# A change to a kernel

A Trainium2 kernel in raw Bass. Each change is traced through the code before it is run; then its result is given, and at the end why.

## The inputs

From the reference program:

~~~python
D_MODEL = 2048
BATCH = 1
SEQ = 256
DEPTH = 2
N_A = DEPTH // 2
N_B = DEPTH - N_A
DIFF_HEADS = 16
DIFF_HEAD_DIM = D_MODEL // DIFF_HEADS // 2
DIFF_V_DIM = 2 * DIFF_HEAD_DIM
SB_HEADS = 16
SB_HEAD_DIM = D_MODEL // SB_HEADS
D_FF = -(-8 * D_MODEL // (3 * 256)) * 256
N_BUCKETS = 32
MAX_DISTANCE = 128
Q_BLOCK = 128
RMS_EPS = 1e-5
kernel_name = "yoco_diff_stickbreaking_trunk"
_drawn_inputs = setup_inputs
def setup_inputs(seed: int = 0) -> dict:
    key = jax.random.key(seed)
    ks = jax.random.split(key, 20)
    D, F = D_MODEL, D_FF
    f32 = jnp.float32
    def w(k, shape, fan_in):
        return jax.random.normal(k, shape, f32) * (fan_in ** -0.5)
    def gain(k, shape):
        return 1.0 + 0.02 * jax.random.normal(k, shape, f32)
    return {
        "x": jax.random.normal(ks[0], (BATCH, SEQ, D), f32),
        "rel_bias": 0.5 * jax.random.normal(ks[1], (N_BUCKETS, DIFF_HEADS), f32),
        "attn_norm_g": gain(ks[2], (DEPTH, D)),
        "ffn_norm_g": gain(ks[3], (DEPTH, D)),
        "diff_w_qkv": w(ks[4], (N_A, D, 3 * D), D),
        "diff_w_o": w(ks[5], (N_A, D, D), D),
        "diff_lambda_q1": 0.1 * jax.random.normal(ks[6], (N_A, DIFF_HEAD_DIM), f32),
        "diff_lambda_k1": 0.1 * jax.random.normal(ks[7], (N_A, DIFF_HEAD_DIM), f32),
        "diff_lambda_q2": 0.1 * jax.random.normal(ks[8], (N_A, DIFF_HEAD_DIM), f32),
        "diff_lambda_k2": 0.1 * jax.random.normal(ks[9], (N_A, DIFF_HEAD_DIM), f32),
        "diff_subln_g": gain(ks[10], (N_A, DIFF_V_DIM)),
        "kv_norm_g": gain(ks[11], (D,)),
        "sb_w_kv": w(ks[12], (D, 2 * D), D),
        "sb_w_q": w(ks[13], (N_B, D, D), D),
        "sb_w_o": w(ks[14], (N_B, D, D), D),
        "ffn_w_gate": w(ks[15], (DEPTH, D, F), D),
        "ffn_w_up": w(ks[16], (DEPTH, D, F), D),
        "ffn_w_down": w(ks[17], (DEPTH, F, D), F),
        "final_norm_g": gain(ks[18], (D,)),
    }
def setup_inputs(seed=0):
    import zlib
    import numpy as np
    out = dict(_drawn_inputs(seed))
    spreads = {}
    factors = {'ffn_norm_g': 3.427,
     'diff_lambda_q1': 2.866,
     'diff_lambda_k2': 8.0,
     'diff_subln_g': 3.328,
     'kv_norm_g': 18.65,
     'final_norm_g': 8.072}
    for name, (base, spread) in spreads.items():
        noise = np.random.default_rng([zlib.crc32(name.encode()), seed]).standard_normal(out[name].shape)
        drawn = base * np.exp(spread * noise) if base else spread * noise
        out[name] = __import__('jax').numpy.asarray(drawn.astype(out[name].dtype))
    for name, factor in factors.items():
        out[name] = (out[name] * factor).astype(out[name].dtype)
    return out
~~~

## The kernel

This version passes the check below. Parts that the changes do not touch are left out, as marked.

~~~python
from collections import namedtuple
from contextlib import ExitStack
import numpy as np
import concourse.bass as bass
from concourse import mybir
F32 = mybir.dt.float32
F32R = mybir.dt.float32r
ALU = mybir.AluOpType
ACT = mybir.ActivationFunctionType
P = 128
D = 2048
S = 256
DEPTH = 2
HEADS = 16
HALF_DIM = 64
D_FF = 5632
EPS = 1e-5
LAMBDA_INIT = 0.2
N_BUCKETS, MAX_DISTANCE = 32, 128
MASKED = -1e30
XT = D // P
CHUNKS = (16, 16, 12)
assert sum(CHUNKS) * P == D_FF
FULL, SHORT = 16, 12
HEAD_UNITS = 3 * HEADS
O_BASE = HEAD_UNITS
FFN_BASE = O_BASE + XT
GU_BASE, DOWN_BASE = [], []
# ... lines 29 to 33 left out
UNITS_PER_LAYER = _u
FULL_PER_LAYER = UNITS_PER_LAYER - XT
SLOTS = 4
TOK = S // P
Unit = namedtuple("Unit", "n slot lap")
def unit(base, per_group, g, off):
    return Unit(base + per_group * g + off, off % SLOTS,
                base // SLOTS + per_group // SLOTS * g + off // SLOTS)
def wait(eng, sem, value):
    if not (isinstance(value, int) and value <= 0):
        eng.wait_ge(sem, value)
def stand_alone(eng):
    eng.nop(nofuse=True)
def for_groups(eng, n, body, peel_first=False, peel_last=False):
    lo, hi = (1 if peel_first else 0), (n - 1 if peel_last else n)
    if peel_first:
        body(0)
    if hi > lo:
        with eng.Fori(lo, hi) as g:
            body(g)
    if peel_last:
        body(n - 1)
def last_two(g, n_groups, j):
    return isinstance(g, int) and g == n_groups - 1 and j >= SLOTS - 2
X_START = XT
X_HEADS = [0, 0]
X_O = [0, 0]
X_ACT = [[0] * 3, [0] * 3]
# ... lines 62 to 64 left out
    X_HEADS[_l] = _x
    _x += XT
    X_O[_l] = _x
# ... lines 68 to 72 left out
X_DOWN0 = X_ACT[0][2] + 2 * XT
G_ATTN, G_FFN, G_KV, G_FINAL, G_SUBLN = (0, 16), (32, 48), 64, 80, 96
N_GAINS = 97
def trunk(nc, w_full, w_short, x, gains, lambdas, rel_bias, bucket_rows, bias_rows, out):
    ctx = ExitStack()
    with ctx:
        def sb(name, shape, dt=F32):
            return ctx.enter_context(nc.sbuf_tensor(name, shape, dt))
        def sem(name):
            return ctx.enter_context(nc.semaphore(name))
        raw = sb("raw", [P, SLOTS, FULL * P])
        w_hi = sb("w_hi", [P, 4, FULL * P // 2], F32R)
        w_lo = sb("w_lo", [P, 4, FULL * P // 2], F32R)
        xa = sb("xa", [P, XT, 2 * S], F32R)
# ... lines 87 to 99 left out
        gain = sb("gain", [P, N_GAINS])
        gain_sub = sb("gain_sub", [P, 1])
        eps = sb("eps", [P, 1])
        lam_in = sb("lam_in", [P, 4, HALF_DIM])
# ... lines 104 to 120 left out
        onehot = sc[0:N_BUCKETS + 1, 1, 0:3 * P]
        rows_sb = a_t[0:HEADS, :]
        bank = [ctx.enter_context(nc.psum_tensor(f"bank{i}", [P, 512], F32)) for i in range(SLOTS)]
        ps_s = [ctx.enter_context(nc.psum_tensor(f"ps_s{i}", [P, 512], F32)) for i in range(2)]
        ps_x = ctx.enter_context(nc.psum_tensor("ps_x", [P, 512], F32))
        ps_y = ctx.enter_context(nc.psum_tensor("ps_y", [P, 512], F32))
        landed = [sem(f"landed{i}") for i in range(SLOTS)]
        x_landed = sem("x_landed")
        consts_landed = sem("consts_landed")
        rows_landed = sem("rows_landed")
        rows_stored = sem("rows_stored")
        bias_landed = [sem(f"bias_landed{i}") for i in range(2)]
        out_stored = sem("out_stored")
        consts_made = sem("consts_made")
        rel_made = sem("rel_made")
        rows_full = sem("rows_full")
        rows_copied = sem("rows_copied")
        turned_in = sem("turned_in")
        h_made = sem("h_made")
# ... lines 140 to 146 left out
        x_lo = sem("x_lo")
# ... lines 148 to 187 left out
        def half(u, s):
            return (2 * u.slot + s) % 4
        def x_tile(buf, t):
            if isinstance(t, int):
                return buf[:, t, 0:S], buf[:, t, S:2 * S]
            return (buf[:, bass.ds(t, 1), 0:S].rearrange("p a s -> p (a s)"),
                    buf[:, bass.ds(t, 1), S:2 * S].rearrange("p a s -> p (a s)"))
        def h_tile(t):
            return h[:, t, :] if isinstance(t, int) else h[:, bass.ds(t, 1), :].rearrange("p a s -> p (a s)")
        def g_col(base, t):
            return gain[:, base + t:base + t + 1] if isinstance(t, int) else gain[:, bass.ds(base + t, 1)]
        def feeds(layer, section):
            if section == "o":
                return [(xa, G_FFN[layer])]
            return [(xa, G_ATTN[1]), (xb, G_KV)] if layer == 0 else []
        block = ctx.enter_context(nc.Block())
        @block.sync
        def _(sp):
            sp.dma_start(raw[:, 2, :], x[0:P, :]).then_inc(x_landed, 16)
            sp.dma_start(raw[:, 3, :], x[P:2 * P, :]).then_inc(x_landed, 16)
            sp.dma_start(gain[:, :], gains).then_inc(consts_landed, 16)
            sp.dma_start(lam_in[:, :, :], lambdas.partition_broadcast(P)).then_inc(consts_landed, 16)
            sp.dma_start(sc[0:N_BUCKETS, 0, 0:HEADS], rel_bias).then_inc(rows_landed, 16)
            sp.dma_start(onehot, bucket_rows).then_inc(rows_landed, 16)
            def load(u, row, src):
                wait(sp, lo_ready, 2 * (u.n - SLOTS) + 2)
                width = FULL * P if src is w_full else SHORT * P
                sp.dma_start(raw[:, u.slot, 0:width], src[row]).then_inc(landed[u.slot], 16)
            def load_bias(head, b):
                wait(sp, max_ready, 2 * (head - 1))
                rows = bass.AP(tensor=bias_rows.tensor, offset=head * 3 * P, ap=[[1, P], [1, S]])
                sp.dma_start(bias[:, b, :], rows).then_inc(bias_landed[b], 16)
            def head_group(g):
                for j in range(4):
                    for r in range(3):
                        u = unit(0, 12, g, 3 * j + r)
                        if isinstance(g, int) and u.n in (2, 3):
                            wait(sp, turned_in, XT // 2)
                        load(u, u.n, w_full)
                    if isinstance(g, int) and j == 0:
                        sp.wait_ge(rows_copied, 1)
                        sp.dma_start(bias_rows, rows_sb).then_inc(rows_stored, 16)
                        sp.wait_ge(rows_stored, 16)
                    load_bias(4 * g + j, j % 2)
            for_groups(sp, HEADS // 4, head_group, peel_first=True)
            for layer in range(DEPTH):
                base = layer * UNITS_PER_LAYER
                first = HEAD_UNITS if layer == 0 else 0
                def group(g, base=base + first, row=layer * FULL_PER_LAYER + first):
                    for j in range(SLOTS):
                        load(unit(base, SLOTS, g, j), row + SLOTS * g + j, w_full)
                def short_group(g, base=base + FULL_PER_LAYER, row=layer * XT):
                    for j in range(SLOTS):
                        load(unit(base, SLOTS, g, j), row + SLOTS * g + j, w_short)
                for_groups(sp, (FULL_PER_LAYER - first) // SLOTS, group)
                for_groups(sp, XT // SLOTS, short_group)
            for b in range(4):
                for t in range(TOK):
                    sp.wait_ge(y_copied, TOK * b + t + 1)
                    sp.dma_start(out[t * P:(t + 1) * P, b * 512:(b + 1) * 512],
                                 raw[:, t, b * 512:(b + 1) * 512]).then_inc(out_stored, 16)
            sp.wait_ge(out_stored, 16 * 4 * TOK)
        @block.tensor
        def _(pe):
            mm = nc.tensor.matmul
            def tile_products(b, u, i, kt, x_buf, n_half, first, last):
                s, o = i // n_half, i % n_half * P
                k = half(u, s)
                mm(bank[b][:, :], w_hi[:, k, o:o + P], x_buf[:, kt, :], start=first, stop=False)
                return mm(bank[b][:, 0:S], w_lo[:, k, o:o + P], x_buf[:, kt, 0:S], start=False, stop=last)
            def products(u, x_buf, n_tiles, x_count):
                pe_half = n_tiles // 2
                wait(pe, summed, u.n - SLOTS + 1)
                for kt in range(n_tiles):
                    if kt % pe_half == 0:
                        wait(pe, lo_ready, 2 * u.n + kt // pe_half + 1)
                    if kt == 0:
                        wait(pe, x_lo, x_count - 1)
                    if kt == n_tiles - 1:
                        wait(pe, x_lo, x_count)
                    last = tile_products(u.slot, u, kt, kt, x_buf, pe_half, kt == 0, kt == n_tiles - 1)
                    if kt % pe_half == pe_half - 1:
                        last.then_inc(used, 1)
            def norm_sum(n):
                pe.wait_ge(ssq_added, XT * (n + 1))
                wait(pe, o_ln, HEADS if n >= 1 else 0)
                wait(pe, rs_ready, n)
                mm(ps_x[:, 0:S], ones[:, :], ssq[:, :], start=True, stop=True).then_inc(norm_full, 1)
            def turn_v(i, layer):
                n = HEADS * layer + i
                pe.wait_ge(took, UNITS_PER_LAYER * layer + 3 * i + 3)
                if layer == 0:
                    wait(pe, o_copied, i)
                else:
                    wait(pe, x_lo, X_DOWN0 + i)
                for t in range(TOK):
                    last = nc.tensor.transpose(ps_y[:, t * P:(t + 1) * P], v_t[:, t * P:(t + 1) * P], ident[:, :])
                last.then_inc(v_turned, 1)
            def weigh_v(i, layer):
                n = HEADS * layer + i
                pe.wait_ge(v_copied, n + 1)
                if layer == 0:
                    pe.wait_ge(a_copied, i + 1)
                else:
                    pe.wait_ge(stick_masked, i + 1)
                mm(ps_y[:, 0:S], v_tok[:, 0:P], a_t[:, 0:S], start=True, stop=False)
                mm(ps_y[:, P:S], v_tok[:, P:2 * P], a_t[:, S:S + P], start=False, stop=True).then_inc(o_full, 1)
            def attention0(r, i):
# ... lines 296 to 312 left out
                elif r == 2:
                    if prev:
                        weigh_v(i - 1, 0)
                    if new:
                        pe.wait_ge(took, 3 * i + 2)
                        wait(pe, max_ready, 2 * i)
                        for m in range(2):
                            rows = slice(m * HALF_DIM, (m + 1) * HALF_DIM)
                            mm(ps_s[m][:, 0:P], q_t[rows, 0:P], k_t[rows, 0:P], start=True, stop=True)
                            last = mm(ps_s[m][:, P:3 * P], q_t[rows, P:S], k_t[rows, :], start=True, stop=True,
                                      skip_group_check=True)
                            last.then_inc(scores_full, 1)
            def attention1(r, i):
                new = not isinstance(i, int) or i < HEADS
# ... lines 327 to 339 left out
                        pe.wait_ge(took, UNITS_PER_LAYER + 3 * i + 2)
                        wait(pe, stick_exp, i)
                        mm(ps_s[0][:, 0:S], k_t[:, 0:P], q_t[:, :], start=True, stop=True, skip_group_check=True)
                        mm(ps_s[0][:, S:3 * P], k_t[:, P:S], q_t[:, P:S], start=False, stop=True,
                           skip_group_check=True).then_inc(scores_full, 1)
            pe.wait_ge(consts_made, 1)
            pe.wait_ge(x_landed, 16 * TOK)
            for t in range(XT):
                b = t // 2 % SLOTS
                if t % 2 == 0:
                    wait(pe, h_made, t // 2 - SLOTS + 1)
                for k in range(TOK):
                    last = nc.tensor.transpose(bank[b][:, (t % 2 * TOK + k) * P:(t % 2 * TOK + k + 1) * P],
                                               raw[:, 2 + k, t * P:(t + 1) * P], ident[:, :])
                if t % 2 == 1:
                    last.then_inc(turned_in, 1)
            pe.wait_ge(rel_made, 1)
            pe.wait_ge(rows_landed, 32)
            mm(ps_y[0:HEADS, 0:3 * P], rel_ext, onehot, start=True, stop=True).then_inc(rows_full, 1)
            pe.wait_ge(rows_copied, 1)
            pe.wait_ge(h_made, XT // 2)
            for layer in range(DEPTH):
                base = layer * UNITS_PER_LAYER
                attention = attention0 if layer == 0 else attention1
                def head_group(g):
                    for j in range(4):
                        i = 4 * g + j
                        for r in range(3):
                            kv = layer == 1 and r > 0
                            products(unit(base, 12, g, 3 * j + r), xb if kv else xa, FULL,
                                     X_START if layer == 0 else X_DOWN0)
                            if isinstance(g, int) and j == 0 and r == 0:
                                norm_sum(2 * layer)
                            attention(r, i)
                for_groups(pe, HEADS // 4, head_group, peel_first=True)
                heads_out = xb if layer == 0 else xc
                for a in range(4):
                    u = unit(base + O_BASE, SLOTS, 0, a)
                    for kk in range(4):
                        kt = 4 * a + kk
                        if kt == XT - 1:
                            if layer == 0:
                                attention(0, HEADS + 1)
                        wait(pe, x_lo, X_HEADS[layer] - XT + kt + 1)
                        if kk % 2 == 0:
                            pe.wait_ge(lo_ready, 2 * u.n + kk // 2 + 1)
# ... lines 386 to 389 left out
                        if kk % 2 == 1:
                            last.then_inc(used, 1)
                    if a < 3:
                        attention(a, HEADS)
                def o_group(g):
                    for j in range(SLOTS):
                        products(unit(base + O_BASE, SLOTS, g, j), heads_out, FULL, X_HEADS[layer])
                with pe.Fori(1, XT // SLOTS) as g:
                    o_group(g)
                for c, tiles in enumerate(CHUNKS):
                    def gu_group(g):
                        for j in range(SLOTS):
                            products(unit(base + GU_BASE[c], SLOTS, g, j), xa, FULL, X_O[layer])
                            if c == 0 and isinstance(g, int) and j == 0:
                                norm_sum(2 * layer + 1)
                    def down_group(g):
                        for j in range(SLOTS):
                            products(unit(base + DOWN_BASE[c], SLOTS, g, j), xc, tiles, X_ACT[layer][c])
                    for_groups(pe, 2 * tiles // SLOTS, gu_group, peel_first=c == 0)
                    for_groups(pe, XT // SLOTS, down_group)
            norm_sum(4)
            for t in range(XT):
# ... lines 412 to 419 left out
                if t % 4 == 3:
                    last.then_inc(y_turned, 1)
        @block.scalar
        def _(act):
            f = nc.scalar.activation
            def split(u, tiles):
                w = tiles // 2 * P
                for s in range(2):
                    if s == 0:
                        act.wait_ge(landed[u.slot], 16 * u.lap + 16)
                    wait(act, used, 2 * u.n + s - 3)
                    f(w_hi[:, half(u, s), 0:w], raw[:, u.slot, s * w:(s + 1) * w], ACT.Copy).then_inc(hi_ready, 1)
            def read_out(u, full=None):
                act.wait_ge(used, 2 * u.n + 2 if full is None else full)
                wait(act, summed, u.n - 1)
                f(tmp[:, u.slot % 2, :], bank[u.slot][:, S:2 * S], ACT.Copy).then_inc(tmp_ready, 1)
            def feed(n, dst, count):
                for d, (buf, g) in enumerate(dst):
                    stand_alone(act)
                    f(x_tile(buf, n)[0], h_tile(n), ACT.Copy, scale=g_col(g, n)).then_inc(x_hi, 1)
            def square(n, done):
                wait(act, ssq_added, done)
                stand_alone(act)
                f(sq[:, :], h_tile(n), ACT.Square).then_inc(sq_ready, 1)
            def norm_scale(n, q_scale):
                act.wait_ge(norm_full, n + 1)
                f(ssq_ln, ps_x[:, 0:S], ACT.Ln, bias=eps[:, 0:1], scale=1.0 / D).then_inc(norm_ln, 1)
                act.wait_ge(norm_ln, n + 1)
                f(rs[:, :], ssq_ln, ACT.Exp, scale=-0.5).then_inc(act_chain, 1)
                act.wait_ge(act_chain, chain_next())
                f(rs_q[:, :], rs[:, :], ACT.Copy, scale=q_scale).then_inc(rs_ready, 1)
            ssq_ln = rs_q[:, :]
            chain = [0]
            def chain_next():
                chain[0] += 1
                return chain[0]
            def attention0(r, i):
# ... lines 457 to 474 left out
                elif r == 2:
# ... lines 476 to 479 left out
                    if new:
                        for m in range(2):
                            act.wait_ge(max_ready, 2 * i + m + 1)
                            for q, cols in enumerate((slice(0, P), slice(P, 3 * P))):
                                c = 2 * m + q
                                last = f(sc[:, m, cols], sc[:, m, cols], ACT.Exp, bias=small[:, c:c + 1],
                                         accum_out=small[:, 4 + c:5 + c])
                            last.then_inc(exp_ready, 1)
            def attention1(r, i):
                new = not isinstance(i, int) or i < HEADS
                prev = not isinstance(i, int) or 1 <= i <= HEADS
                if r == 0 and prev:
                    act.wait_ge(v_turned, HEADS + i)
                    wait(act, o_full, HEADS + i - 1)
                    f(v_tok[:, :], ps_y[:, 0:S], ACT.Copy).then_inc(v_copied, 1)
                    act.wait_ge(cum_full, i)
                    f(a_t[:, :], ps_s[0][:, 0:3 * P], ACT.Exp).then_inc(stick_exp, 1)
                elif r == 2:
                    if prev:
                        act.wait_ge(o_full, HEADS + i)
                        stand_alone(act)
                        f(x_tile(xc, i - 1)[0], ps_y[:, 0:S], ACT.Copy).then_inc(x_hi, 1)
                    if new:
                        act.wait_ge(scores_full, 2 * HEADS + i + 1)
                        wait(act, cum_full, i)
                        f(sc[:, 1, :], ps_s[0][:, 0:3 * P], ACT.Abs).then_inc(sp_parts, 1)
                        act.wait_ge(sp_parts, 3 * i + 1)
                        f(sc[:, 1, :], sc[:, 1, :], ACT.Exp, scale=-1.0).then_inc(sp_parts, 1)
                        act.wait_ge(sp_parts, 3 * i + 2)
                        f(sc[:, 1, :], sc[:, 1, :], ACT.Ln, bias=1.0).then_inc(sp_parts, 1)
            act.wait_ge(consts_landed, 32)
            act.wait_ge(lam_sums, 2)
            f(lam_s[:, 2:4], lam_s[:, 0:2], ACT.Exp).then_inc(lam_exps, 1)
            f(gain_sub[:, 0:1], gain[:, G_SUBLN:G_SUBLN + 1], ACT.Copy, scale=1.0 - LAMBDA_INIT).then_inc(sub_made, 1)
            act.wait_ge(ssq_zeroed, 1)
            for t in range(XT):
                act.wait_ge(h_made, t // 2 + 1)
                feed(t, [(xa, G_ATTN[0])], t)
                square(t, t)
                if t in (3, 7):
                    split(unit(0, SLOTS, 0, t // 4), FULL)
            for layer in range(DEPTH):
                base = layer * UNITS_PER_LAYER
                attention = attention0 if layer == 0 else attention1
                def head_group(g):
                    for j in range(4):
                        for r in range(3):
                            off = 3 * j + r
                            read_out(unit(base, 12, g, off))
                            if isinstance(g, int) and off == 0:
                                norm_scale(2 * layer, (HALF_DIM if layer == 0 else P) ** -0.5)
                            split(unit(base, 12, g, off + 2), FULL)
                            attention(r, 4 * g + j)
                for_groups(act, HEADS // 4, head_group, peel_first=True)
                def residual_unit(u, n, next_tiles, dst, norm, full=None):
                    read_out(u, full)
                    if next_tiles:
                        split(Unit(u.n + 2, (u.slot + 2) % SLOTS, u.lap + (u.slot + 2) // SLOTS), next_tiles)
                    if norm is not None:
                        act.wait_ge(took, u.n + 1)
                        feed(n, dst, 0)
                        square(n, XT * norm + n)
                for a in range(3):
                    split(unit(base + O_BASE, SLOTS, 0, a + 2), FULL)
                    attention(a, HEADS)
                if layer == 0:
                    attention(0, HEADS + 1)
                    attention(1, HEADS + 1)
                split(unit(base + O_BASE, SLOTS, 1, 1), FULL)
                for n in range(4):
                    residual_unit(unit(base + O_BASE, SLOTS, 0, n), n, 0, feeds(layer, "o"), 2 * layer + 1,
                                  2 * (base + O_BASE) + 2 * SLOTS)
                with act.Fori(1, XT // SLOTS) as g:
                    for j in range(SLOTS):
                        residual_unit(unit(base + O_BASE, SLOTS, g, j), SLOTS * g + j, FULL, feeds(layer, "o"),
                                      2 * layer + 1)
                for c, tiles in enumerate(CHUNKS):
                    last_chunk = c == len(CHUNKS) - 1
                    n_groups = 2 * tiles // SLOTS
                    pairs = base // UNITS_PER_LAYER * sum(CHUNKS) + sum(CHUNKS[:c])
                    def gu_group(g):
                        for j in range(SLOTS):
                            u = unit(base + GU_BASE[c], SLOTS, g, j)
                            read_out(u)
                            if c == 0 and isinstance(g, int) and g == 0 and j == 0:
                                norm_scale(2 * layer + 1, 1.0)
                            split(unit(base + GU_BASE[c], SLOTS, g, j + 2),
                                  SHORT if last_chunk and last_two(g, n_groups, j) else FULL)
                            act.wait_ge(took, u.n + 1)
                            pair = 2 * g + j // 2
                            if j % 2 == 0:
                                f(gate_silu[:, :], gate[:, :], ACT.Silu).then_inc(silu_ready, 1)
                            else:
                                stand_alone(act)
                                f(x_tile(xc, pair)[0], hidden[:, :], ACT.Copy).then_inc(x_hi, 1)
# ... lines 575 to 577 left out
                    def down_group(g):
                        for j in range(SLOTS):
                            if not last_chunk:
                                nxt = FULL
                            elif last_two(g, n_down, j):
                                nxt = 0 if layer == DEPTH - 1 else FULL
                            else:
                                nxt = SHORT
                            residual_unit(unit(base + DOWN_BASE[c], SLOTS, g, j), SLOTS * g + j, nxt,
                                          feeds(layer, "down"), norm)
                    for_groups(act, n_down, down_group, peel_last=last_chunk)
            norm_scale(4, 1.0)
            spare = (bank + ps_s + [ps_x, ps_y])
            for b in range(4):
                act.wait_ge(y_turned, b + 1)
                for k in range(TOK):
                    f(raw[:, k, b * 512:(b + 1) * 512], spare[4 * k + b][:, :], ACT.Copy).then_inc(y_copied, 1)
        @block.vector
        def _(dve):
            v = nc.vector
            def split(u, tiles):
                w = tiles // 2 * P
                for s in range(2):
                    dve.wait_ge(hi_ready, 2 * u.n + s + 1)
                    k = half(u, s)
                    v.tensor_tensor(w_lo[:, k, 0:w], raw[:, u.slot, s * w:(s + 1) * w],
                                    w_hi[:, k, 0:w].bitcast(F32), ALU.subtract).then_inc(lo_ready, 1)
            def read_out(u):
                dve.wait_ge(tmp_ready, u.n + 1)
                wait(dve, took, u.n - 1)
                v.tensor_tensor(total[:, u.slot % 2, :], bank[u.slot][:, 0:S], tmp[:, u.slot % 2, :],
                                ALU.add).then_inc(summed, 1)
            def feed(n, dst, count):
                for d, (buf, g) in enumerate(dst):
                    hi, lo = x_tile(buf, n)
                    dve.wait_ge(x_hi, count + d + 1)
                    v.scalar_tensor_tensor(lo, h_tile(n), g_col(g, n), hi.bitcast(F32),
                                           ALU.mult, ALU.subtract).then_inc(x_lo, 1)
# ... lines 616 to 651 left out
            def biased_scores(i, b, lap):
# ... lines 653 to 656 left out
                for m in range(2):
# ... lines 658 to 661 left out
                    last = v.tensor_tensor_reduce(sc[:, m, P:3 * P], ps_s[m][:, P:3 * P], rev[:, :], 1.0, MASKED,
                                                  ALU.add, ALU.max, small[:, 15 + 2 * m:16 + 2 * m])
                    last.then_inc(bias_chain, 1)
                    dve.wait_ge(bias_chain, 2 * i + m + 1)
                    v.tensor_scalar(small[:, 2 * m:2 * m + 2], small[:, 14 + 2 * m:16 + 2 * m], -1.0, None, ALU.mult)\
                     .then_inc(max_ready, 1)
            def attention1(r, i, b=0, lap=0):
                new = not isinstance(i, int) or i < HEADS
                prev = not isinstance(i, int) or 1 <= i <= HEADS
                if r == 2:
                    if prev:
                        hi, lo = x_tile(xc, i - 1)
                        dve.wait_ge(x_hi, X_DOWN0 + i)
                        v.tensor_tensor(lo, ps_y[:, 0:S], hi.bitcast(F32), ALU.subtract).then_inc(x_lo, 1)
                    if new:
                        dve.wait_ge(sp_parts, 3 * i + 3)
                        v.scalar_tensor_tensor(sc[:, 0, :], ps_s[0][:, 0:3 * P], 0.0, sc[:, 1, :],
                                               ALU.max, ALU.add).then_inc(sp_ready, 1)
            v.memset(sc[N_BUCKETS:N_BUCKETS + 1, 0, 0:HEADS], MASKED).then_inc(rel_made, 1)
            dve.wait_ge(consts_landed, 32)
            for m in range(2):
                v.tensor_tensor_reduce(lam_in[:, 2 * m, :], lam_in[:, 2 * m, :], lam_in[:, 2 * m + 1, :], 1.0, 0.0,
                                       ALU.mult, ALU.add, lam_s[:, m:m + 1]).then_inc(lam_sums, 1)
            for t in range(XT // 2):
                dve.wait_ge(turned_in, t + 1)
                v.tensor_copy(h[:, 2 * t:2 * t + 2, :].rearrange("p a s -> p (a s)"), bank[t % SLOTS][:, :])\
                 .then_inc(h_made, 1)
                for n in (2 * t, 2 * t + 1):
                    dve.wait_ge(h_made, t + 1)
                    feed(n, [(xa, G_ATTN[0])], n)
                if t in (1, 3):
                    split(unit(0, SLOTS, 0, t // 2), FULL)
            dve.wait_ge(rows_full, 1)
            v.tensor_copy(rows_sb, ps_y[0:HEADS, 0:3 * P]).then_inc(rows_copied, 1)
            dve.wait_ge(lam_exps, 1)
            v.tensor_tensor(lam_s[:, 4:5], lam_s[:, 3:4], lam_s[:, 2:3], ALU.subtract).then_inc(lam_made, 1)
            dve.wait_ge(lam_made, 1)
            v.tensor_scalar(lam_s[:, 5:6], lam_s[:, 4:5], -LAMBDA_INIT, None, ALU.add).then_inc(lam_made, 1)
            dve.wait_ge(lam_made, 2)
            dve.wait_ge(sub_made, 1)
            for layer in range(DEPTH):
                base = layer * UNITS_PER_LAYER
                attention = attention0 if layer == 0 else attention1
                def head_group(g):
                    for j in range(4):
                        for r in range(3):
                            read_out(unit(base, 12, g, 3 * j + r))
                            split(unit(base, 12, g, 3 * j + r + 2), FULL)
                            attention(r, 4 * g + j, j % 2, 2 * g + j // 2)
                for_groups(dve, HEADS // 4, head_group, peel_first=True)
                def residual_unit(u, n, next_tiles, dst, count):
                    read_out(u)
                    if next_tiles:
                        split(Unit(u.n + 2, (u.slot + 2) % SLOTS, 0), next_tiles)
                    feed(n, dst, count)
                for a in range(3):
                    split(unit(base + O_BASE, SLOTS, 0, a + 2), FULL)
                    attention(a, HEADS)
                if layer == 0:
                    attention(0, HEADS + 1)
                    attention(1, HEADS + 1)
                split(unit(base + O_BASE, SLOTS, 1, 1), FULL)
                for n in range(4):
                    residual_unit(unit(base + O_BASE, SLOTS, 0, n), n, 0, feeds(layer, "o"), X_HEADS[layer] + n)
                with dve.Fori(1, XT // SLOTS) as g:
                    for j in range(SLOTS):
                        residual_unit(unit(base + O_BASE, SLOTS, g, j), SLOTS * g + j, FULL, feeds(layer, "o"),
                                      X_HEADS[layer] + SLOTS * g + j)
                for c, tiles in enumerate(CHUNKS):
                    last_chunk = c == len(CHUNKS) - 1
# ... lines 732 to 734 left out
                    def gu_group(g):
                        for j in range(SLOTS):
                            read_out(unit(base + GU_BASE[c], SLOTS, g, j))
                            split(unit(base + GU_BASE[c], SLOTS, g, j + 2),
                                  SHORT if last_chunk and last_two(g, n_groups, j) else FULL)
                            pair = 2 * g + j // 2
                            if j % 2 == 1:
                                hi, lo = x_tile(xc, pair)
                                dve.wait_ge(x_hi, x_before + pair + 1)
                                v.tensor_tensor(lo, hidden[:, :], hi.bitcast(F32), ALU.subtract).then_inc(x_lo, 1)
                    for_groups(dve, n_groups, gu_group, peel_last=last_chunk)
                    n_down = XT // SLOTS
                    dst = feeds(layer, "down") if last_chunk else []
                    def down_group(g):
                        for j in range(SLOTS):
                            if not last_chunk:
                                nxt = FULL
                            elif last_two(g, n_down, j):
                                nxt = 0 if layer == DEPTH - 1 else FULL
                            else:
                                nxt = SHORT
                            n = SLOTS * g + j
                            residual_unit(unit(base + DOWN_BASE[c], SLOTS, g, j), n, nxt, dst,
                                          X_ACT[layer][c] + 2 * n)
# ... lines 759 to 777 left out
            def add_square(count):
                pool.wait_ge(sq_ready, count)
                wait(pool, ssq_added, count - 1)
                p.tensor_tensor(ssq[:, :], ssq[:, :], sq[:, :], ALU.add).then_inc(ssq_added, 1)
            def clear_squares(norm):
                pool.wait_ge(norm_full, norm + 1)
                p.memset(ssq[:, :], 0.0).then_inc(ssq_zeroed, 1)
                pool.wait_ge(ssq_zeroed, norm + 2)
            for t in range(XT):
                add_square(t + 1)
            def attention0(r, i):
                prev2 = not isinstance(i, int) or i >= 2
                if r == 0 and prev2:
                    pool.wait_ge(o_rs_ready, i - 1)
                    p.tensor_tensor(o_rs[:, :], o_raw[:, :], o_rs[:, :], ALU.mult).then_inc(o_normed, 1)
            def diagonals(buf):
                stand_alone(pool)
                d = buf.rearrange("p (a b) -> p a b", a=3)[:, 0:3:2, :]
                return p.affine_select(out=d, in_=d, compare_op=ALU.is_gt, fill=0.0, base=0,
                                       pattern=[[0, 2], [1, P]], channel_multiplier=-1)
            def attention1(r, i):
                new = not isinstance(i, int) or i < HEADS
                prev = not isinstance(i, int) or 1 <= i <= HEADS
                if r == 0 and prev:
                    pool.wait_ge(stick_exp, i)
                    diagonals(a_t[:, :]).then_inc(stick_masked, 1)
                elif r == 2 and new:
                    pool.wait_ge(sp_ready, i + 1)
                    diagonals(sc[:, 0, :]).then_inc(sp_masked, 1)
# ... lines 807 to 809 left out
                def head_group(g):
                    for j in range(4):
                        i = 4 * g + j
                        for r in range(3):
                            u = unit(base, 12, g, 3 * j + r)
                            if isinstance(g, int) and j == 0 and r == 0:
                                clear_squares(2 * layer)
                                pool.wait_ge(rs_ready, 2 * layer + 1)
                            pool.wait_ge(summed, u.n + 1)
                            if r == 2:
                                wait(pool, v_turned, HEADS * layer + i)
                            else:
                                wait(pool, scores_full, 2 * i if layer == 0 else 2 * HEADS + i)
                            p.tensor_tensor((q_t, k_t, v_t)[r][:, :], total[:, u.slot % 2, :],
                                            (rs_q if r == 0 else rs)[:, :], ALU.mult).then_inc(took, 1)
                            attention(r, i)
# ... lines 826 to 830 left out
                def residual_unit(u, n, count):
                    pool.wait_ge(summed, u.n + 1)
                    p.tensor_tensor(h_tile(n), h_tile(n), total[:, u.slot % 2, :], ALU.add).then_inc(took, 1)
                    if count is not None:
                        add_square(count)
                def o_group(g):
                    for j in range(SLOTS):
                        n = SLOTS * g + j
                        residual_unit(unit(base + O_BASE, SLOTS, g, j), n, XT * (2 * layer + 1) + n + 1)
# ... lines 840 to 842 left out
                    def gu_group(g):
                        for j in range(SLOTS):
                            u = unit(base + GU_BASE[c], SLOTS, g, j)
                            if c == 0 and isinstance(g, int) and j == 0:
                                clear_squares(2 * layer + 1)
                                pool.wait_ge(rs_ready, 2 * layer + 2)
                            pair = 2 * g + j // 2
                            pool.wait_ge(summed, u.n + 1)
                            if j % 2 == 0:
                                p.tensor_tensor(gate[:, :], total[:, u.slot % 2, :], rs[:, :], ALU.mult)\
                                 .then_inc(took, 1)
                                pool.wait_ge(silu_ready, pairs + pair + 1)
                                p.tensor_tensor(gate_w[:, :], gate_silu[:, :], rs[:, :], ALU.mult)\
                                 .then_inc(w_ready, 1)
                            else:
                                pool.wait_ge(w_ready, pairs + pair + 1)
                                pool.wait_ge(x_lo, X_ACT[layer][c] - tiles + pair)
                                p.tensor_tensor(hidden[:, :], total[:, u.slot % 2, :], gate_w[:, :], ALU.mult)\
                                 .then_inc(took, 1)
                    for_groups(pool, 2 * tiles // SLOTS, gu_group, peel_first=c == 0)
                    def down_group(g):
                        for j in range(SLOTS):
                            n = SLOTS * g + j
                            residual_unit(unit(base + DOWN_BASE[c], SLOTS, g, j), n,
                                          XT * (2 * layer + 2) + n + 1 if c == len(CHUNKS) - 1 else None)
                    for_groups(pool, XT // SLOTS, down_group)
def bucket_rows_by_shape():
    rows = np.zeros((N_BUCKETS + 1, 3 * P), np.float32)
    exact = N_BUCKETS // 2
    n = np.arange(3 * P - (P - 1))
    nf = np.maximum(n, 1).astype(np.float32)
    large = exact + (np.log(nf / np.float32(exact)) / np.float32(np.log(MAX_DISTANCE / exact))
                     * np.float32(N_BUCKETS - exact)).astype(np.int32)
    bucket = np.where(n < exact, n, np.minimum(large, N_BUCKETS - 1))
    rows[bucket, n + P - 1] = 1.0
    rows[N_BUCKETS, 0:P - 1] = 1.0
    return rows
def weight_units(inputs):
    def cols(w):
        k, n = w.shape
        return w.reshape(k // P, P, n // P, P).transpose(2, 1, 0, 3)
    full = np.empty((DEPTH * FULL_PER_LAYER, P, FULL * P), np.float32)
    short = np.empty((DEPTH * XT, P, SHORT * P), np.float32)
    for layer in range(DEPTH):
# ... lines 887 to 915 left out
def kernel(**inputs):
# ... lines 917 to 919 left out
    full, short = weight_units(inputs)
    def tiles_of(g):
        return g.reshape(XT, P).T
    gains = np.concatenate([tiles_of(inputs["attn_norm_g"][0]), tiles_of(inputs["attn_norm_g"][1]),
                            tiles_of(inputs["ffn_norm_g"][0]), tiles_of(inputs["ffn_norm_g"][1]),
                            tiles_of(inputs["kv_norm_g"]), tiles_of(inputs["final_norm_g"]),
                            inputs["diff_subln_g"][0].reshape(P, 1)], axis=1)
# ... lines 927 to 934 left out
    aps = {k: nc.dram_tensor(k, v.shape, F32, kind="ExternalInput").ap() for k, v in arrays.items()}
    bias_rows = nc.dram_tensor("bias_rows", (HEADS, 3 * P), F32, kind="Internal").ap()
    out = nc.dram_tensor("out", (S, D), F32, kind="ExternalOutput").ap()
# ... lines 938 to 942 left out
~~~

## The check

Each version is built for the chip and then run in the instruction-level simulator with its race detector on. The run must end, and the outputs must be finite and agree with the reference within bounds. A version can fail by a data race, a semaphore race, a deadlock, NaN or inf, wrong values, a read of memory that it has not written, or a refusal by the build. The simulator fills memory that was never written with NaN and refuses most reads of bytes that still belong to an earlier tile.

## Change 1, to the kernel above

~~~diff
--- before.py
+++ after.py
@@ -18,6 +18,7 @@
 LAMBDA_INIT = 0.2
 N_BUCKETS, MAX_DISTANCE = 32, 128
 MASKED = -1e30
+LN_EXP = "natural_log_exp_and_others"
 XT = D // P
 CHUNKS = (16, 16, 12)
 assert sum(CHUNKS) * P == D_FF
@@ -124,8 +125,9 @@
         ps_s = [ctx.enter_context(nc.psum_tensor(f"ps_s{i}", [P, 512], F32)) for i in range(2)]
         ps_x = ctx.enter_context(nc.psum_tensor("ps_x", [P, 512], F32))
         ps_y = ctx.enter_context(nc.psum_tensor("ps_y", [P, 512], F32))
+        all_banks = [bank[0], ps_y, ps_x] + ps_s + bank[1:]
         landed = [sem(f"landed{i}") for i in range(SLOTS)]
-        x_landed = sem("x_landed")
+        x_landed = [sem(f"x_landed{i}") for i in range(4)]
         consts_landed = sem("consts_landed")
         rows_landed = sem("rows_landed")
         rows_stored = sem("rows_stored")
@@ -203,10 +205,16 @@
         block = ctx.enter_context(nc.Block())
         @block.sync
         def _(sp):
-            sp.dma_start(raw[:, 2, :], x[0:P, :]).then_inc(x_landed, 16)
-            sp.dma_start(raw[:, 3, :], x[P:2 * P, :]).then_inc(x_landed, 16)
-            sp.dma_start(gain[:, :], gains).then_inc(consts_landed, 16)
-            sp.dma_start(lam_in[:, :, :], lambdas.partition_broadcast(P)).then_inc(consts_landed, 16)
+            x_fourth = D // 4
+            for c in range(4):
+                cols = slice(c * x_fourth, (c + 1) * x_fourth)
+                sp.dma_start(raw[:, 2:4, cols], x[:, cols].rearrange("(t p) d -> p t d", p=P))\
+                  .then_inc(x_landed[c], 16)
+                if c == 0:
+                    sp.dma_start(gain[:, :], gains).then_inc(consts_landed, 16)
+                    sp.dma_start(lam_in[:, :, :], lambdas.partition_broadcast(P)).then_inc(consts_landed, 16)
+                if c == 2:
+                    sp.dma_start(raw[:, 0, :], w_full[0]).then_inc(landed[0], 16)
             sp.dma_start(sc[0:N_BUCKETS, 0, 0:HEADS], rel_bias).then_inc(rows_landed, 16)
             sp.dma_start(onehot, bucket_rows).then_inc(rows_landed, 16)
             def load(u, row, src):
@@ -223,7 +231,8 @@
                         u = unit(0, 12, g, 3 * j + r)
                         if isinstance(g, int) and u.n in (2, 3):
                             wait(sp, turned_in, XT // 2)
-                        load(u, u.n, w_full)
+                        if not (isinstance(g, int) and u.n == 0):
+                            load(u, u.n, w_full)
                     if isinstance(g, int) and j == 0:
                         sp.wait_ge(rows_copied, 1)
                         sp.dma_start(bias_rows, rows_sb).then_inc(rows_stored, 16)
@@ -255,16 +264,18 @@
                 k = half(u, s)
                 mm(bank[b][:, :], w_hi[:, k, o:o + P], x_buf[:, kt, :], start=first, stop=False)
                 return mm(bank[b][:, 0:S], w_lo[:, k, o:o + P], x_buf[:, kt, 0:S], start=False, stop=last)
-            def products(u, x_buf, n_tiles, x_count):
+            def products(u, x_buf, n_tiles, x_count, per_tile=0):
                 pe_half = n_tiles // 2
                 wait(pe, summed, u.n - SLOTS + 1)
                 for kt in range(n_tiles):
                     if kt % pe_half == 0:
                         wait(pe, lo_ready, 2 * u.n + kt // pe_half + 1)
-                    if kt == 0:
-                        wait(pe, x_lo, x_count - 1)
-                    if kt == n_tiles - 1:
-                        wait(pe, x_lo, x_count)
+                    if per_tile:
+                        pe.wait_ge(x_lo, x_count - per_tile * (n_tiles - 1 - kt))
+                    elif kt == 0:
+                        pe.wait_ge(x_lo, x_count - 1)
+                    elif kt == n_tiles - 1:
+                        pe.wait_ge(x_lo, x_count)
                     last = tile_products(u.slot, u, kt, kt, x_buf, pe_half, kt == 0, kt == n_tiles - 1)
                     if kt % pe_half == pe_half - 1:
                         last.then_inc(used, 1)
@@ -343,21 +354,18 @@
                         mm(ps_s[0][:, S:3 * P], k_t[:, P:S], q_t[:, P:S], start=False, stop=True,
                            skip_group_check=True).then_inc(scores_full, 1)
             pe.wait_ge(consts_made, 1)
-            pe.wait_ge(x_landed, 16 * TOK)
             for t in range(XT):
-                b = t // 2 % SLOTS
-                if t % 2 == 0:
-                    wait(pe, h_made, t // 2 - SLOTS + 1)
+                if t % 4 == 0:
+                    pe.wait_ge(x_landed[t // 4], 16)
                 for k in range(TOK):
-                    last = nc.tensor.transpose(bank[b][:, (t % 2 * TOK + k) * P:(t % 2 * TOK + k + 1) * P],
+                    last = nc.tensor.transpose(all_banks[t // 2][:, (t % 2 * TOK + k) * P:(t % 2 * TOK + k + 1) * P],
                                                raw[:, 2 + k, t * P:(t + 1) * P], ident[:, :])
                 if t % 2 == 1:
                     last.then_inc(turned_in, 1)
             pe.wait_ge(rel_made, 1)
             pe.wait_ge(rows_landed, 32)
+            pe.wait_ge(h_made, 2)
             mm(ps_y[0:HEADS, 0:3 * P], rel_ext, onehot, start=True, stop=True).then_inc(rows_full, 1)
-            pe.wait_ge(rows_copied, 1)
-            pe.wait_ge(h_made, XT // 2)
             for layer in range(DEPTH):
                 base = layer * UNITS_PER_LAYER
                 attention = attention0 if layer == 0 else attention1
@@ -366,9 +374,10 @@
                         i = 4 * g + j
                         for r in range(3):
                             kv = layer == 1 and r > 0
+                            first = isinstance(g, int) and j == 0 and r == 0
                             products(unit(base, 12, g, 3 * j + r), xb if kv else xa, FULL,
-                                     X_START if layer == 0 else X_DOWN0)
-                            if isinstance(g, int) and j == 0 and r == 0:
+                                     X_START if layer == 0 else X_DOWN0, (layer + 1) * first)
+                            if first:
                                 norm_sum(2 * layer)
                             attention(r, i)
                 for_groups(pe, HEADS // 4, head_group, peel_first=True)
@@ -399,8 +408,9 @@
                 for c, tiles in enumerate(CHUNKS):
                     def gu_group(g):
                         for j in range(SLOTS):
-                            products(unit(base + GU_BASE[c], SLOTS, g, j), xa, FULL, X_O[layer])
-                            if c == 0 and isinstance(g, int) and j == 0:
+                            first = c == 0 and isinstance(g, int) and j == 0
+                            products(unit(base + GU_BASE[c], SLOTS, g, j), xa, FULL, X_O[layer], int(first))
+                            if first:
                                 norm_sum(2 * layer + 1)
                     def down_group(g):
                         for j in range(SLOTS):
@@ -507,6 +517,7 @@
                         f(sc[:, 1, :], sc[:, 1, :], ACT.Exp, scale=-1.0).then_inc(sp_parts, 1)
                         act.wait_ge(sp_parts, 3 * i + 2)
                         f(sc[:, 1, :], sc[:, 1, :], ACT.Ln, bias=1.0).then_inc(sp_parts, 1)
+            nc.scalar.preload_act_table_set(LN_EXP)
             act.wait_ge(consts_landed, 32)
             act.wait_ge(lam_sums, 2)
             f(lam_s[:, 2:4], lam_s[:, 0:2], ACT.Exp).then_inc(lam_exps, 1)
@@ -516,11 +527,14 @@
                 act.wait_ge(h_made, t // 2 + 1)
                 feed(t, [(xa, G_ATTN[0])], t)
                 square(t, t)
-                if t in (3, 7):
-                    split(unit(0, SLOTS, 0, t // 4), FULL)
+                if t == 7:
+                    split(unit(0, SLOTS, 0, 0), FULL)
+            split(unit(0, SLOTS, 0, 1), FULL)
             for layer in range(DEPTH):
                 base = layer * UNITS_PER_LAYER
                 attention = attention0 if layer == 0 else attention1
+                if layer > 0:
+                    nc.scalar.preload_act_table_set(LN_EXP)
                 def head_group(g):
                     for j in range(4):
                         for r in range(3):
@@ -531,8 +545,10 @@
                             split(unit(base, 12, g, off + 2), FULL)
                             attention(r, 4 * g + j)
                 for_groups(act, HEADS // 4, head_group, peel_first=True)
-                def residual_unit(u, n, next_tiles, dst, norm, full=None):
+                def residual_unit(u, n, next_tiles, dst, norm, full=None, other=None):
                     read_out(u, full)
+                    if other is not None and n == 0:
+                        split(other, FULL)
                     if next_tiles:
                         split(Unit(u.n + 2, (u.slot + 2) % SLOTS, u.lap + (u.slot + 2) // SLOTS), next_tiles)
                     if norm is not None:
@@ -545,10 +561,9 @@
                 if layer == 0:
                     attention(0, HEADS + 1)
                     attention(1, HEADS + 1)
-                split(unit(base + O_BASE, SLOTS, 1, 1), FULL)
                 for n in range(4):
                     residual_unit(unit(base + O_BASE, SLOTS, 0, n), n, 0, feeds(layer, "o"), 2 * layer + 1,
-                                  2 * (base + O_BASE) + 2 * SLOTS)
+                                  2 * (base + O_BASE) + 2 * SLOTS, unit(base + O_BASE, SLOTS, 1, 1))
                 with act.Fori(1, XT // SLOTS) as g:
                     for j in range(SLOTS):
                         residual_unit(unit(base + O_BASE, SLOTS, g, j), SLOTS * g + j, FULL, feeds(layer, "o"),
@@ -586,6 +601,7 @@
                             residual_unit(unit(base + DOWN_BASE[c], SLOTS, g, j), SLOTS * g + j, nxt,
                                           feeds(layer, "down"), norm)
                     for_groups(act, n_down, down_group, peel_last=last_chunk)
+            nc.scalar.preload_act_table_set(LN_EXP)
             norm_scale(4, 1.0)
             spare = (bank + ps_s + [ps_x, ps_y])
             for b in range(4):
@@ -684,13 +700,14 @@
                                        ALU.mult, ALU.add, lam_s[:, m:m + 1]).then_inc(lam_sums, 1)
             for t in range(XT // 2):
                 dve.wait_ge(turned_in, t + 1)
-                v.tensor_copy(h[:, 2 * t:2 * t + 2, :].rearrange("p a s -> p (a s)"), bank[t % SLOTS][:, :])\
+                v.tensor_copy(h[:, 2 * t:2 * t + 2, :].rearrange("p a s -> p (a s)"), all_banks[t][:, :])\
                  .then_inc(h_made, 1)
                 for n in (2 * t, 2 * t + 1):
                     dve.wait_ge(h_made, t + 1)
                     feed(n, [(xa, G_ATTN[0])], n)
-                if t in (1, 3):
-                    split(unit(0, SLOTS, 0, t // 2), FULL)
+                if t == 3:
+                    split(unit(0, SLOTS, 0, 0), FULL)
+            split(unit(0, SLOTS, 0, 1), FULL)
             dve.wait_ge(rows_full, 1)
             v.tensor_copy(rows_sb, ps_y[0:HEADS, 0:3 * P]).then_inc(rows_copied, 1)
             dve.wait_ge(lam_exps, 1)
@@ -709,8 +726,10 @@
                             split(unit(base, 12, g, 3 * j + r + 2), FULL)
                             attention(r, 4 * g + j, j % 2, 2 * g + j // 2)
                 for_groups(dve, HEADS // 4, head_group, peel_first=True)
-                def residual_unit(u, n, next_tiles, dst, count):
+                def residual_unit(u, n, next_tiles, dst, count, other=None):
                     read_out(u)
+                    if other is not None and n == 0:
+                        split(other, FULL)
                     if next_tiles:
                         split(Unit(u.n + 2, (u.slot + 2) % SLOTS, 0), next_tiles)
                     feed(n, dst, count)
@@ -720,9 +739,9 @@
                 if layer == 0:
                     attention(0, HEADS + 1)
                     attention(1, HEADS + 1)
-                split(unit(base + O_BASE, SLOTS, 1, 1), FULL)
                 for n in range(4):
-                    residual_unit(unit(base + O_BASE, SLOTS, 0, n), n, 0, feeds(layer, "o"), X_HEADS[layer] + n)
+                    residual_unit(unit(base + O_BASE, SLOTS, 0, n), n, 0, feeds(layer, "o"), X_HEADS[layer] + n,
+                                  unit(base + O_BASE, SLOTS, 1, 1))
                 with dve.Fori(1, XT // SLOTS) as g:
                     for j in range(SLOTS):
                         residual_unit(unit(base + O_BASE, SLOTS, g, j), SLOTS * g + j, FULL, feeds(layer, "o"),
~~~

### Trace

1. Hunks in order.
 - A new constant `LN_EXP` names an activation table set.
 - `all_banks` lists bank0, ps_y, ps_x, ps_s0, ps_s1, bank1, bank2, bank3. `x_landed` becomes four semaphores.
 - sync: x arrives in four column slices into `raw[:, 2:4]`. Unit 0 goes early into `raw[:, 0]`, and its later load is skipped.
 - PE `products` gains `per_tile` waits on x_lo. The start-up transposes use eight banks. The waits on rows_copied and on h_made 8 go, and h_made 2 comes before the rows matmul.
 - The first product of each head section and of each gate/up section uses `per_tile`.
 - ACT gets three table preloads. The splits of units 0 and 1 move, as does the split of O unit 5.
 - DVE copies from `all_banks[t]` and makes the same split moves.

2. The x loads. Slice c covers columns 512c to 512c+511. The destination `raw[:, 2:4, cols]` is [128, 2, 512], and the source `x[:, cols].rearrange("(t p) d -> p t d", p=P)` is also [128, 2, 512], with token t*128+p. PE reads `raw[:, 2 + k, t * P:(t + 1) * P]`, so k is the token block. At t=0, 4, 8, 12 it waits `x_landed[t // 4]` at 16. Tile 7 ends at column 1023, the end of slice 1; tile 15 ends at 2047. Each semaphore has one DMA and the full 16 is awaited, which the Trainium skill's DMA page requires. Partitions are in dim 0 on the SBUF side, so addressing is sound.

3. Is unit 0 loaded exactly once? The early DMA raises landed[0] to 16 and writes slot 0, which x does not use. In `head_group(0)`, j=0, r=0 gives u.n=0 and is skipped; later groups carry a register g and load. Unit 4 in slot 0 waits lo_ready 2, which follows both reads of unit 0. ACT waits `16 * u.lap + 16` = 16 with lap 0. Units 2 and 3 still wait turned_in 8, which the loop reaches at t=15. The x slots are therefore not overwritten early.

4. Start-up banks: eight pairs, eight different PSUM tensors, so no bank repeats and the old reuse wait has no purpose. DVE copies `all_banks[t]` after turned_in t+1, matching PE's `all_banks[t // 2]`. PE is writing another bank by then, so no collision follows.
 What takes the place of the removed waits at the next writers?
 - ps_y: the rows matmul waits h_made 2; the copy at t=1 is that of all_banks[1]=ps_y. Closed.
 - bank0: unit 0's first product waits x_lo 16-15=1, raised by DVE after `dve.wait_ge(h_made, 1)`, hence after bank0's copy.
 - ps_x: norm_sum(0) comes after kt=15, where x_lo 16 was awaited; that feed follows h_made 8. This also covers bank1..3 and both ps_s.

5. Is the removed rows_copied wait on PE needed? DVE reads ps_y into rows_sb. The next printed PE write of ps_y is in `turn_v(0, 0)`, which waits took 3. Pool's third took follows summed 3, raised by DVE's read_out of unit 2, queued after the rows copy. The Trainium skill states that the VectorE queue is strict FIFO and that an op starts only after the previous one drains (its no-wait exceptions concern starting, and explicit waits on rows_full, lam_made 2 and tmp_ready stand between here). Those waits include `dve.wait_ge(tmp_ready, 1)`, which depends on PE's unit 0, long afterwards. The copy is finished. The exact place of turn_v in attention0 is left out, but its own wait is printed.
 rows_sb aliases a_t: sync waits rows_copied and rows_stored before the first load_bias. The write of a_t in attention0 is left out; the change does not alter it, and the printed bias loads follow the store.
 rel_ext and onehot lie in sc; DVE itself waits rows_full before it goes on to scores.

6. Does `per_tile` count properly? Layer 0 heads: kt=0 waits 1, kt=7 waits 8, kt=15 waits 16. One feed per tile gives x_lo n+1 after tile n. DVE waited x_hi for that tile first, so both halves are present.
 Layer 1 heads: per_tile=(1+1)*True=2. X_DOWN0 = X_ACT[0][2]+32; kt=0 waits X_ACT+2, kt=8 waits X_ACT+18, kt=15 waits X_ACT+32. Layer 0's down feeds write xa then xb for each n, so X_ACT+2n+2 covers xa tile n.
 Gate/up: per_tile=1; kt waits X_O-15+kt = X_HEADS+kt+1, and "o" feeds xa once per n. Correct.
 Only DVE increments x_lo in the printed lines, so no other engine can meet these thresholds. Register trips have `first` False, so `per_tile` is 0 and the old thresholds apply, all positive, which suits the plain `wait_ge`.

7. Can starting earlier hurt an old reader or block? PE reads xa sooner; its writers are gated as before. The first unit's bank still waits summed. PE stalling on x_lo inside a unit holds back only later PE work; the feeds need down or O products that PE issued earlier. No cycle.

8. Splits of units 0 and 1 at start. ACT at t=7 feeds tile 7, squares, then splits unit 0 (landed[0], used −3 and −2: no wait). DVE after t=3 waits hi_ready 1 and 2. ACT's tile 7 needs h_made 4, done by DVE before its split; Pool supplies ssq_added. ACT's tile 8 needs h_made 5, after DVE's split, whose hi_ready ACT has already issued. Unit 1 goes last on both: used is −1 and 0, w halves 2 and 3, hi_ready 3 and 4. Landed[1] is issued by sync before its wait for turned_in. DVE then waits rows_full, which PE gives without needing rows_copied. PE's unit 0 needs lo_ready 1 and 2 only. Everything proceeds.

9. Moved split of O unit 5. With O the base of the section, ACT formerly waited used 2O+7, 2O+8. Now read_out of unit O+0 first waits used 2O+8, already satisfying both. ACT order: units 2, 3, 4, read_out 0, 5, then 6 in the Fori; DVE's order is the same, so hi_ready 2n+s+1 still names the right split. Is there a circle? PE's unit O+4 needs summed O+1 and lo_ready of unit 4, split earlier; unit O+5 needs this split, which follows read_out 0 only. The next_tiles argument is 0, so nothing is split twice. With `other` None the register comparison `n == 0` is never evaluated.

10. Preloads: `natural_log_exp_and_others` is a set named by the Trainium skill, holding exp and ln. The call itself is not shown there, and its acceptance by the builder cannot be read from these lines. The skill says a back-end pass puts a load before every activation that needs one, so Silu after a preload is served. A preload touches no listed buffer or semaphore.

11. Weighing: no race, miscount or cycle was found. The riskiest new access is unit 0's write of bank0 and ps_y's rows write without the old h_made 8 wait; `pe.wait_ge(h_made, 2)` and `x_count - per_tile * (n_tiles - 1 - kt)` close them. What remains is the preload's acceptance and the left-out lines. The forecast is a pass.

Verdict before the run: it passes the check (chance of passing: 88 in 100).

### Result

The version passed the check.

## Why change 1 passed

A near version failed with a data race:

~~~text
PsumBankConflict: PSUM bank conflict (core 0): PE WRITE(bank0) and the earlier DVE READ(bank0) both use PSUM bank 0, partitions 0-31, and nothing orders them: the earlier instruction is DVE instruction #20 and engine PE is only synchronized with DVE instructions through #18.
Prior Instruction I-10123 : DVE TensorCopy wait:S[turned_in]>=5 out=[dt.float32@h_set+2048:[[4096, 128], [1, 512]]] in=[dt.float32@bank0_set:[[512, 128], [1, 512]]]  update:S[h_made]++1
[cut]
~~~

From that version to this one:

~~~diff
--- before.py
+++ after.py
@@ -126,5 +126,5 @@
         ps_x = ctx.enter_context(nc.psum_tensor("ps_x", [P, 512], F32))
         ps_y = ctx.enter_context(nc.psum_tensor("ps_y", [P, 512], F32))
-        all_banks = [ps_y, ps_x] + ps_s[::-1] + bank
+        all_banks = [bank[0], ps_y, ps_x] + ps_s + bank[1:]
         landed = [sem(f"landed{i}") for i in range(SLOTS)]
         x_landed = [sem(f"x_landed{i}") for i in range(4)]
@@ -365,5 +365,5 @@
             pe.wait_ge(rel_made, 1)
             pe.wait_ge(rows_landed, 32)
-            pe.wait_ge(h_made, 1)
+            pe.wait_ge(h_made, 2)
             mm(ps_y[0:HEADS, 0:3 * P], rel_ext, onehot, start=True, stop=True).then_inc(rows_full, 1)
             for layer in range(DEPTH):
~~~

The place most easily broken is PE's first product of unit 0. It writes bank0 while DVE may still be copying the start-up transposes, because `pe.wait_ge(h_made, XT // 2)` is gone. At kt=0 PE now waits only `lo_ready` 1 and `x_lo` 16-15=1. `all_banks = [bank[0], ps_y, ps_x] + ps_s + bank[1:]` puts bank0 at t=0, and DVE raises `x_lo` 1 only after `dve.wait_ge(h_made, 1)`, so bank0's copy is done.

The near version put bank0 at index 4. Its message names that copy: DVE TensorCopy, `turned_in`>=5, #20, unordered against PE's write of bank0. PE was synchronised through #18, likely the first split of unit 0 (`lo_ready` 1), which stands in DVE's queue after the copies t=0 to 3 and before t=4.

Banks 1 to 3, ps_s and ps_x sit later but are written after kt=15's `x_lo` 16, which follows all eight copies. ps_y sits at index 1, so the rows matmul needs `pe.wait_ge(h_made, 2)`; with ps_y at index 0, 1 was enough.

The deciding rule, from the message and the Trainium skill's PSUM page, is that two engines must not touch one PSUM bank and quadrant unordered. The chip was not run.

The trace in hindsight. The forecast was right. Step 4 decided it: `h_made` 2 closes ps_y, `x_lo` 1 follows bank0's copy, and 16 covers the rest. `lo_ready` 1 orders bank0 as well, which the step does not use.

Step 11 is false in "ps_y's rows write without the old h_made 8 wait": the old `pe.wait_ge(h_made, XT // 2)` stood after that matmul, and ps_y held no transposes then, so the new need is `h_made` 2.

Step 5's "long afterwards" is timing, not order; what holds is that read_out of unit 2 is queued on DVE behind the rows copy. The step also lists `rows_full` among the waits that stand between; DVE awaits it before the rows copy, not after. Its turn_v call site, the a_t write and `rel_ext` rest on left-out lines.

Step 7's "The first unit's bank still waits summed" is empty for unit 0, whose threshold is -3; there step 4's `x_lo` 1 does the work. Step 1's "of each gate/up section" holds only for the first chunk of each layer, `c == 0`. The recounted thresholds in steps 6, 8 and 9 agree. The pass settles step 10's doubt whether the builder accepts the preload.

To carry over. When a wait for all start-up copies is replaced by finer per-tile waits, match each PSUM bank's place in the copy order with what PE has awaited by that bank's next write.
